# A change to a kernel

A Trainium2 kernel in raw Bass for eight cores. Each change is traced through the code before it is run; then its result is given, and at the end why.

## The inputs

From the reference program:

~~~python
D_MODEL = 1024
BATCH = 16
SEQ = 256
DEPTH = 2
DEC_BATCH = 4
DEC_SEQ = 1024
GRID_W = 64
GROUP_W = D_MODEL // 4
CONV_W = 31
CHUNK = 128
GMLP_HEADS = 4
GMLP_HD = GROUP_W // GMLP_HEADS
POOL_WINDOWS = (2, 4, 8, 16)
POOL_GROUPS = len(POOL_WINDOWS)
POOL_GW = GROUP_W // POOL_GROUPS
RET_HEADS = 4
RET_HD = GROUP_W // RET_HEADS
RET_CHUNK = 128
ROPE_BASE = 10000.0
D_FF = -(-8 * D_MODEL // (3 * 256)) * 256
IN_COLS = 11 * GROUP_W
EPS = 1e-6
F32 = jnp.float32
def setup_inputs(seed: int = 0) -> dict:
    key = jax.random.key(seed)
    ks = jax.random.split(key, 32)
    nrm = lambda k, shape, s: jax.random.normal(k, shape, F32) * s
    gam = 1.0 - 2.0 ** jnp.linspace(-5.0, -12.0, RET_HEADS, dtype=F32)
    logit = jnp.log(gam) - jnp.log1p(-gam)
    return {
        'x_prompt': nrm(ks[0], (BATCH, SEQ, D_MODEL), 1.0),
        'x_sample': nrm(ks[1], (DEC_BATCH, DEC_SEQ, D_MODEL), 1.0),
        'state_ret': nrm(ks[2], (DEC_BATCH, DEPTH, 2, RET_HEADS, RET_HD, RET_HD), 0.25),
        'c': nrm(ks[3], (DEC_BATCH, D_MODEL), 1.0),
        'c_ctx': nrm(ks[4], (D_MODEL,), 1.0),
        'w_ada': nrm(ks[5], (DEPTH, D_MODEL, 6 * D_MODEL), 0.5 * D_MODEL ** -0.5),
        'b_ada': nrm(ks[6], (DEPTH, 6 * D_MODEL), 0.02),
        'g_norm1': 1.0 + nrm(ks[7], (DEPTH, D_MODEL), 0.02),
        'g_norm2': 1.0 + nrm(ks[8], (DEPTH, D_MODEL), 0.02),
        'w_in': nrm(ks[9], (DEPTH, D_MODEL, IN_COLS), D_MODEL ** -0.5),
        'w_out': nrm(ks[10], (DEPTH, D_MODEL, D_MODEL), D_MODEL ** -0.5),
        'conv_dw': nrm(ks[11], (DEPTH, CONV_W, GROUP_W), CONV_W ** -0.5),
        'conv_b': nrm(ks[12], (DEPTH, GROUP_W), 0.02),
        'conv_ln_g': 1.0 + nrm(ks[13], (DEPTH, GROUP_W), 0.02),
        'conv_ln_b': nrm(ks[14], (DEPTH, GROUP_W), 0.02),
        'conv_pw': nrm(ks[15], (DEPTH, GROUP_W, GROUP_W), GROUP_W ** -0.5),
        'gmlp_ws': nrm(ks[16], (DEPTH, GMLP_HEADS, CHUNK, CHUNK), CHUNK ** -0.5),
        'gmlp_b': 1.0 + nrm(ks[17], (DEPTH, GMLP_HEADS, CHUNK), 0.02),
        'pool_w': nrm(ks[18], (DEPTH, POOL_GROUPS, POOL_GW, POOL_GW), POOL_GW ** -0.5),
        'pool_scale': 1.0 + nrm(ks[19], (DEPTH, GROUP_W), 0.02),
        'ret_decay': logit[None, None, :] + nrm(ks[20], (DEPTH, 2, RET_HEADS), 0.05),
        'w_ffn_in': nrm(ks[21], (DEPTH, D_MODEL, 2 * D_FF), D_MODEL ** -0.5),
        'w_ffn_out': nrm(ks[22], (DEPTH, D_FF, D_MODEL), D_FF ** -0.5),
        'g_final': 1.0 + nrm(ks[23], (D_MODEL,), 0.02),
    }
~~~

## The kernel

This version passes the check below. Parts that the changes do not touch are left out, as marked.

~~~python
import contextlib
import math
import numpy as np
import concourse.bass as bass
import concourse.mybir as mybir
from concourse.bass_utils import run_bass_kernel_spmd
F32 = mybir.dt.float32
BF16 = mybir.dt.bfloat16
ALU = mybir.AluOpType
AF = mybir.ActivationFunctionType
DEPTH = 2
DFF = 2816
EPS = 1e-6
FFN_ORDER = ([(j, half) for half in range(2) for j in range(4)] + [(j, half) for j in range(4, 22) for half in range(2)])
FIRST_MODS = (2, 3, 0, 1)
MODS = [(l, cc) for l in range(DEPTH) for cc in FIRST_MODS + tuple(range(4, 12))]
# ... lines 17 to 19 left out
NSLOT = 4
SLOTW = 4096
ACT_WORDS = 12416
ARENA_WORDS = 17792
POOL_W = (2, 4, 8, 16)
class Sig:
    def __init__(self, prog, name, step=1):
        self.sem = prog.stack.enter_context(prog.nc.semaphore(name))
        self.value = prog.counts.setdefault(name, {})
        self.final = prog.final
        self.step = step
        self.n = 0
    def mark(self, *key):
        self.n += self.step
        if self.final:
            assert self.value[key] == self.n, (key, self.n)
        else:
            assert key not in self.value, key
            self.value[key] = self.n
        return self.sem
    def at(self, *key):
        return self.value[key] if self.final else self.value.get(key, 1)
# ... lines 42 to 44 left out
class Arena:
# ... lines 46 to 53 left out
    def alloc(self, dtype, shape):
# ... lines 55 to 66 left out
        elif len(shape) == 4:
            ap = ap.rearrange("p (a b c) -> p a b c", a=shape[1], b=shape[2])
        elif len(shape) == 5:
# ... lines 70 to 110 left out
    add('Pm', 128)
    return off, cur
SPBF_OFF, NB = _spbf_layout()
class Ring:
    def __init__(self, prog, name, tiles):
        self.tiles = tiles
        self.order = prog.counts.setdefault(name + "_order", {})
        self.final = prog.final
        self.n = 0
        self.full = Sig(prog, name + "_full")
        self.by_act = Sig(prog, name + "_by_act")
        self.by_dve = Sig(prog, name + "_by_dve")
    def take(self, e, *key):
        if not self.final:
            self.order[key] = self.n
            self.order[self.n] = key
        assert self.order[key] == self.n
        before = self.order.get(self.n - len(self.tiles))
        self.n += 1
        if before is not None:
            reader = self.by_dve if before in self.by_dve.value else self.by_act
            e.wait_ge(reader.sem, reader.at(*before))
        return self.of(*key)
    def of(self, *key):
        return self.tiles[self.order.get(key, 0) % len(self.tiles)]
# ... lines 136 to 142 stand in the diff
                 (('ada', l, 8), 3), (('ada', l, 9), 0), (('gu', l), 3), (('wo', l, 0), 0), (('wo', l, 1), 1),
                 (('ffi', l, 0), 2), (('ada', l, 10), 3), (('ffi', l, 1), 3), (('ffi', l, 2), 0), (('ada', l, 11), 1), (('ffi', l, 3), 1)]
        for jj in range(4, 11):
            if l == 0 and jj < 8:
                names.append((('ada', 1, FIRST_MODS[jj - 4]), (jj + 2) % 4))
            names.append((('ffi', l, jj), (jj + 2) % 4))
        names += [(('ffo', l, i // 8, i % 8), (1 + i) % 4) for i in range(16)]
        order += [(name, (slot + l) % 4) for name, slot in names]
    return order
def _chunk_row(name):
    kind, l = name[0], name[1]
    per_layer = {k: n // 2 for k, n, _ in CHUNK_KINDS}[kind]
    return l * per_layer + (name[-1] if len(name) > 2 else 0)
def _chunk_view(name, s):
    kind = name[0]
    if kind in ('rk', 'rq', 'gu'):
        return s.rearrange("p (kt t c) -> p kt t c", kt=8, t=4)
    if kind == 'pool':
        return s[:, 0:2048].rearrange("p (kt c) -> p kt c", kt=8)
    if kind == 'dg':
        return s[:, 0:3968].rearrange("p (k c) -> p k c", k=31)
    if kind == 'ffi':
        return s.rearrange("p (kt two c) -> p kt two c", kt=8, two=2)
    if kind == 'ffo':
        return s[:, 0:2816].rearrange("p (j c) -> p j c", j=22)
    return s.rearrange("p (kt c) -> p kt c", kt=8)
def _emit(counts, final):
    nc = bass.Bass("TRN2", target_bir_lowering=False)
    dram_in = lambda n, s: nc.dram_tensor(n, s, F32, kind="ExternalInput").ap()
# ... lines 172 to 176 left out
    d_w = {kind: dram_in("w_" + kind, [n, 128, words]) for kind, n, words in CHUNK_KINDS}
    words_of = {kind: words for kind, _, words in CHUNK_KINDS}
    d_y = nc.dram_tensor("yT", [1024, 1024], F32, kind="ExternalOutput").ap()
    d_st = nc.dram_tensor("st", [2, 128, 1024], F32, kind="ExternalOutput").ap()
    with contextlib.ExitStack() as st:
        prog = Prog(nc, st, counts, final)
        T = lambda name, shape, dt: st.enter_context(nc.sbuf_tensor(name, shape, dt))
        xT = T("xT_sb", [128, 8, 1024], F32)
        hT = T("hT", [128, 8, 1024], BF16)
        yT = T("yTm", [128, 8, 1024], BF16)
        wring = T("wring", [128, NSLOT, SLOTW], BF16)
        arena_t = T("arena", [128, ARENA_WORDS], F32)
# ... lines 189 to 198 left out
        mod_l = [T("mod%d" % i, [128, 48], F32) for i in range(2)]
# ... lines 200 to 208 left out
        ps = [st.enter_context(nc.psum_tensor("ps%d" % i, [128, 512], F32)) for i in range(8)]
        blk = st.enter_context(nc.Block())
        HS = [slice(0, 512), slice(512, 1024)]
# ... lines 212 to 227 left out
        A = Arena(arena_t, ARENA_WORDS)
# ... lines 229 to 250 left out
        acc = A.alloc(F32, [128, 2, 1024])
        A.reset()
        act = A.alloc(BF16, [128, 22, 1024])
        sgt = A.alloc(F32, [128, 2, 512])
        assert A.off <= ACT_WORDS, A.off
        A.reset()
        s_gmlp = A.alloc(F32, [128, 2, 1024])
        sg = A.alloc(BF16, [128, 2, 1024])
        raw_w = raw.rearrange("p a b c -> p (a b c)")
        sigt = raw_w.bitcast(F32).rearrange("p (a b) -> p a b", a=2)
        am = raw_w.rearrange("p (a b) -> p a b", a=2)
        kept = yT[:, 0:2, :].rearrange("p a b -> p (a b)").bitcast(F32).rearrange("p (a b) -> p a b", a=4)
        dpb = yT[:, 4:6, :]
        qd = [yT[:, t, :] for t in (2, 3, 6, 7)]
        o_sb = ntmp.rearrange("p (t h) c -> p t h c", t=2)
        ob = sqb[:, 0:4, :].rearrange("p (t h) c -> p t h c", t=2)
        rso = rs_n
        big = Ring(prog, "big", ps[0:3])
        duo = Ring(prog, "duo", ps[3:5])
        turn = Ring(prog, "turn", ps[5:7])
        solo = Ring(prog, "solo", ps[7:8])
        sp_in = Sig(prog, "sp_in", 16)
        tab_in = Sig(prog, "tab_in", 16)
        sb_in = Sig(prog, "sb_in", 16)
        rope_in = Sig(prog, "rope_in", 16)
# ... lines 276 to 284 stand in the diff
        dec_act = Sig(prog, "dec_act")
        sq_done = Sig(prog, "sq_done")
        ln_done = Sig(prog, "ln_done")
        rs_done = Sig(prog, "rs_done")
        h_done = Sig(prog, "h_done")
        o_sq = Sig(prog, "o_sq")
        rso_done = Sig(prog, "rso_done")
        s_bf = Sig(prog, "s_bf")
        c_bf = Sig(prog, "c_bf")
# ... lines 294 to 299 stand in the diff
        mask_done = Sig(prog, "mask_done")
        sq_pair = Sig(prog, "sq_pair")
        n_done = Sig(prog, "n_done")
        modA_done = Sig(prog, "modA_done")
        mod_done = Sig(prog, "mod_done")
        hbd_zero = Sig(prog, "hbd_zero")
        qd_done = Sig(prog, "qd_done")
        s_scaled = Sig(prog, "s_scaled")
        s_step = Sig(prog, "s_step")
        o_norm = Sig(prog, "o_norm")
        y_ret = Sig(prog, "y_ret")
        pad_zero = Sig(prog, "pad_zero")
        h_edge = Sig(prog, "h_edge")
        c_norm = Sig(prog, "c_norm")
        pool_d = Sig(prog, "pool_d")
        x_final = Sig(prog, "x_final")
        pool_step = Sig(prog, "pool_step")
# ... lines 317 to 322 stand in the diff
            i = chunk_no[name]
            return slot_in[slot_of[i]].sem, slot_in[slot_of[i]].at(i)
        def state_before(i):
            if i == 0:
                return Sbuf[:, 0, :]
            return Sbuf[:, 1 + i // 2 % 2, :] if i % 2 else kept[:, i // 2 - 1, :]
# ... lines 329 to 336 stand in the diff
            for kt in range(8):
                for g in range(4):
                    ins = e.matmul(prow[g * 32:(g + 1) * 32, 0:128].rearrange("p (q j) -> p q j", q=4), lhsT=silu_c[:, kt, :],
                                   rhs=wv[:, kt, :, g, :], start=(kt == 0), stop=(kt == 7), tile_position=(0, g * 32), skip_group_check=True)
            ins.then_inc(duo.full.mark('mod', l, cc), 1)
        def pe_stats(e, l, w, half):
            pst = solo.take(e, 'stats', l, w, half)
            for kt in range(0, 8, 2):
                e.wait_ge(sq_pair.sem, sq_pair.at(l, w, half, kt))
                ins = e.matmul(pst[:], lhsT=ones_bf[:], rhs=sqb[:, kt, :], start=(kt == 0), stop=(kt == 6))
            ins.then_inc(solo.full.mark('stats', l, w, half), 1)
        def pe_project(e, wv_kt, l, w, half, *key, fine=False):
            pst = big.take(e, *key)
            if not fine:
                e.wait_ge(h_done.sem, h_done.at(l, w, half, 7))
            for kt in range(8):
                if fine:
                    e.wait_ge(h_done.sem, h_done.at(l, w, half, kt))
                ins = e.matmul(pst[:], lhsT=wv_kt(kt), rhs=hT[:, kt, HS[half]], start=(kt == 0), stop=(kt == 7))
            ins.then_inc(big.full.mark(*key), 1)
        def pe_rope(e, l, u):
            s, h, half = UNITS[u]
            e.wait_ge(big.by_dve.sem, big.by_dve.at('qk', l, s, h, half))
            ps2 = duo.take(e, 'rope', l, u)
            e.matmul(ps2[:], lhsT=ident, rhs=raw[:, 0, u % 2, :], start=True, stop=False)
            e.matmul(ps2[:], lhsT=Pm, rhs=raw[:, 1, u % 2, :], start=False, stop=True).then_inc(duo.full.mark('rope', l, u), 1)
        def pe_heads(e, l):
            for u, (s, h, half) in enumerate(UNITS):
                name = ('rk', l) if s == 0 else ('rq', l)
                if half == 0 and h == 0:
                    e.wait_ge(*w_here(name))
                wv = wview(name)
                pe_project(e, lambda kt: wv[:, kt, h, :], l, 0, half, 'qk', l, s, h, half, fine=(s == 0 and h == 0))
# ... lines 370 to 375 left out
                if u in (10, 13):
                    pe_mod(e, l, 4 + (u - 10) // 3)
            pe_rope(e, l, 15)
        def pe_pool_proj(e, l):
            wv = wview(('pool', l))
            e.wait_ge(*w_here(('pool', l)))
            for ti in range(2):
                for half in range(2):
                    pe_project(e, lambda kt: wv[:, kt, ti * 128:(ti + 1) * 128], l, 0, half, 'p', l, ti, half)
        def pe_key_transpose(e, l):
            e.wait_ge(duo.by_act.sem, duo.by_act.at('rope', l, 15))
            for h in range(4):
# ... lines 388 to 390 left out
                for c in range(8):
                    cs = slice(c * 128, (c + 1) * 128)
                    ins = e.transpose(out=pT[:, cs], in_=QK[:, 0, h, cs], identity=ident)
                ins.then_inc(turn.full.mark('tp', l, h), 1)
        def pe_values(e, l):
            wv = wview(('vv', l))
            e.wait_ge(*w_here(('vv', l)))
            for c in range(8):
                pst = big.take(e, 'vv', l, c)
                for kt in range(8):
                    ins = e.matmul(pst[:], lhsT=hT[:, kt, c * 128:(c + 1) * 128], rhs=wv[:, kt, :], start=(kt == 0), stop=(kt == 7))
# ... lines 402 to 415 left out
        def pe_conv_proj(e, l):
            cv = wview(('conv', l))
            e.wait_ge(*w_here(('conv', l)))
# ... lines 419 to 427 left out
        def pe_scores(e, l, c):
            cs = slice(c * 128, (c + 1) * 128)
            ps2 = [duo.take(e, 'att', l, c, d) for d in range(2)]
            for h in range(4):
                for d in range(2):
                    r = slice(d * 64, (d + 1) * 64)
                    ins = e.matmul(ps2[d][:, h * 128:(h + 1) * 128], lhsT=QK[r, 0, h, cs], rhs=QK[r, 1, h, cs], start=True, stop=True,
                                   tile_position=(d * 64, 0))
                    if h == 3:
                        ins.then_inc(duo.full.mark('att', l, c, d), 1)
        def pe_taps(e, l, c, part):
            ti, half = (c // 2) % 2, c // 4
            if c % 2 == 0 and part == 0:
                if c < 4:
                    e.wait_ge(*w_here(('dg', l, ti)))
# ... lines 443 to 445 left out
            dg = wview(('dg', l, ti))
            k0 = (c % 2) * 16 + part * 8
# ... lines 448 to 452 left out
        def pe_read_out(e, l, c):
            cs = slice(c * 128, (c + 1) * 128)
            oc = slice((c % 4) * 128, (c % 4 + 1) * 128)
# ... lines 456 to 458 left out
            e.wait_ge(duo.by_dve.sem, duo.by_dve.at('att', l, c, 1))
            for ti in range(2):
# ... lines 461 to 463 left out
                for part in range(3):
                    for hl in range(2):
                        h = 2 * ti + hl
                        v_h = vv[:, c, 256 + h * 64:256 + (h + 1) * 64]
                        lhsT, rhs = ((Sb[:, c, h, :], qd[h][:, cs]), (v_h, am[:, c % 2, h * 128:(h + 1) * 128]),
                                     (v_h, am[:, c % 2, 512 + h * 128:512 + (h + 1) * 128]))[part]
                        ins = e.matmul(psO[hl * 64:(hl + 1) * 64, oc], lhsT=lhsT, rhs=rhs, start=(part == 0), stop=(part == 2),
# ... lines 471 to 497 left out
        def pe_attention(e, l):
            pe_scores(e, l, 0)
            for c in range(8):
                pe_taps(e, l, c, 0)
                if c == 0:
                    pe_mod(e, l, 6)
                elif c == 4:
                    pe_c_mean(e, l, 0)
                elif c == 5:
                    pe_o_mean(e, l, 1, 0)
                elif c == 6:
# ... lines 509 to 512 left out
                if c == 2:
                    pe_mod(e, l, 7)
                elif c == 3:
                    pe_mod(e, l, 8)
                elif c == 4:
                    pe_o_mean(e, l, 0, 0)
                elif c == 5:
                    pe_c_var(e, l, 0)
                elif c == 6:
                    pe_o_var(e, l, 1, 0)
                    pe_mod(e, l, 9)
                pe_read_out(e, l, c)
        def pe_gate(e, l, ti, half):
            pst = duo.take(e, 'gate', l, ti, half)
# ... lines 527 to 531 left out
            ins.then_inc(duo.full.mark('gate', l, ti, half), 1)
# ... lines 533 to 537 left out
        def pe_gated(e, l):
            gu = wview(('gu', l))
            e.wait_ge(*w_here(('gu', l)))
# ... lines 541 to 565 left out
        def pe_out_proj(e, l):
            wv = [wview(('wo', l, hh)) for hh in range(2)]
            for half in range(2):
# ... lines 569 to 572 left out
                for ct in range(8):
                    if half == 0 and ct % 4 == 0:
                        e.wait_ge(*w_here(('wo', l, ct // 4)))
                    pst = big.take(e, 'wo', l, half, ct)
                    for kt in range(8):
                        ins = e.matmul(pst[:], lhsT=wv[ct // 4][:, kt, (ct % 4) * 128:(ct % 4 + 1) * 128], rhs=yT[:, kt, HS[half]],
# ... lines 579 to 582 left out
                    elif half == 0 and ct in (5, 6):
                        pe_pw(e, l, 1, ct - 5)
                    elif half == 1 and ct == 2:
                        pe_stats(e, l, 1, 0)
                    elif half == 1 and ct == 5:
                        pe_mod(e, l, 10)
        def pe_ffn(e, l):
            for n, (j, half) in enumerate(FFN_ORDER):
                wv = wview(('ffi', l, j // 2))
                cols = slice(j % 2 * 128, (j % 2 + 1) * 128)
                if j % 2 == 0 and half == 0:
                    e.wait_ge(*w_here(('ffi', l, j // 2)))
                pe_project(e, lambda kt: wv[:, kt, 0, cols], l, 1, half, 'G', l, j, half, fine=(j == 0))
                if n == 0:
                    pe_stats(e, l, 1, 1)
                pe_project(e, lambda kt: wv[:, kt, 1, cols], l, 1, half, 'Up', l, j, half, fine=(j == 0))
                if n == 6:
                    pe_mod(e, l, 11)
                elif l == 0 and n in (11, 15, 19, 23):
                    pe_mod(e, 1, FIRST_MODS[n // 4 - 2])
            for half in range(2):
                e.wait_ge(big.by_dve.sem, big.by_dve.at('Up', l, 21, half))
                for ct in range(8):
                    wv = wview(('ffo', l, half, ct))
                    e.wait_ge(*w_here(('ffo', l, half, ct)))
                    pst = big.take(e, 'ffo', l, half, ct)
                    for j in range(22):
                        ins = e.matmul(pst[:], lhsT=wv[:, j, :], rhs=act[:, j, HS[half]], start=(j == 0), stop=(j == 21))
                    ins.then_inc(big.full.mark('ffo', l, half, ct), 1)
                    if half == 1 and ct == 0:
                        pe_stats(e, l + 1, 0, 0)
        @blk.tensor
        def tensor(e):
            e.wait_ge(const_set.sem, const_set.at())
            pe_mod(e, 0, FIRST_MODS[0])
            pe_stats(e, 0, 0, 0)
            for cc in FIRST_MODS[1:]:
                pe_mod(e, 0, cc)
            for l in range(DEPTH):
                pe_heads(e, l)
                pe_pool_proj(e, l)
                pe_key_transpose(e, l)
                pe_values(e, l)
                pe_conv_proj(e, l)
                pe_attention(e, l)
                pe_gated(e, l)
                pe_out_proj(e, l)
                pe_ffn(e, l)
            pe_stats(e, 2, 0, 1)
        def x_ready(e, l, w, half, kt):
            if l == 0 and w == 0:
                e.wait_ge(x_in[half][kt].sem, x_in[half][kt].at())
            elif w == 1:
                e.wait_ge(big.by_dve.sem, big.by_dve.at('wo', l, half, kt))
            else:
                e.wait_ge(big.by_dve.sem, big.by_dve.at('ffo', l - 1, half, kt))
        def act_sq(e, l, w, half, kt):
            x_ready(e, l, w, half, kt)
            if half:
                e.wait_ge(solo.full.sem, solo.full.at('stats', l, w, 0))
            e.activation(out=sqb[:, kt, :], in_=xT[:, kt, HS[half]], func=AF.Square).then_inc(sq_done.mark(l, w, half, kt), 1)
        def act_rs(e, l, w, half):
            e.wait_ge(solo.full.sem, solo.full.at('stats', l, w, half))
            e.activation(out=rs_n[:, half, :], in_=solo.of('stats', l, w, half)[:], func=AF.Ln, bias=EPS, scale=1.0).then_inc(
                solo.by_act.mark('stats', l, w, half), 1)
            e.wait_ge(solo.by_act.sem, solo.by_act.at('stats', l, w, half))
            e.activation(out=rs_n[:, half, :], in_=rs_n[:, half, :], func=AF.Exp, scale=-0.5).then_inc(rs_done.mark(l, w, half), 1)
        def act_shift(e, l, w, half, kt):
# ... lines 651 to 653 left out
            e.activation(out=hT[:, kt, HS[half]], in_=ntmp[:, kt % 4, :], func=AF.Identity,
# ... lines 655 to 669 left out
        def act_heads(e, l):
            for u, (s, h, half) in enumerate(UNITS):
# ... lines 672 to 676 left out
                e.wait_ge(duo.full.sem, duo.full.at('rope', l, u))
                e.activation(out=QK[:, s, h, HS[half]], in_=duo.of('rope', l, u)[:], func=AF.Copy).then_inc(
                    duo.by_act.mark('rope', l, u), 1)
# ... lines 680 to 682 left out
        def act_pool_values(e, l):
            if l == 0:
                e.wait_ge(pad_zero.sem, pad_zero.at('p'))
            for ti in range(2):
                for half in range(2):
                    e.wait_ge(big.full.sem, big.full.at('p', l, ti, half))
                    e.activation(out=pp[:, ti, 2 * half:2 * half + 2, 8:264],
                                 in_=big.of('p', l, ti, half)[:].rearrange("p (s x) -> p s x", s=2), func=AF.Copy).then_inc(
                        big.by_act.mark('p', l, ti, half), 1)
            for c in range(8):
                e.wait_ge(big.full.sem, big.full.at('vv', l, c))
                e.activation(out=vv[:, c, :], in_=big.of('vv', l, c)[:], func=AF.Copy).then_inc(big.by_act.mark('vv', l, c), 1)
        def act_state(e, l, i):
# ... lines 696 to 701 left out
            for d in range(2):
                r = slice(d * 64, (d + 1) * 64)
                c = 7 - i if d else i
                e.activation(out=Sb[r, c, :, :], in_=src[r, :].rearrange("p (h x) -> p h x", h=4), func=AF.Copy,
# ... lines 706 to 723 left out
        def act_c_bf(e, l, half):
# ... lines 725 to 727 left out
            e.activation(out=lnb[:], in_=acc[:, :, HS[half]], func=AF.Copy).then_inc(c_bf.mark(l, half), 1)
# ... lines 729 to 733 left out
        def act_o_out(e, l, ti, half):
            e.wait_ge(turn.full.sem, turn.full.at('o', l, ti, half))
            e.activation(out=o_sb[:, ti, half, :], in_=turn.of('o', l, ti, half)[:], func=AF.Copy)
            e.activation(out=ob[:, ti, half, :], in_=turn.of('o', l, ti, half)[:], func=AF.Copy).then_inc(
# ... lines 738 to 765 left out
        def act_pw(e, l, half, to):
            e.wait_ge(solo.full.sem, solo.full.at('pw', l, half, to))
            e.wait_ge(st_out.sem, st_out.at(l))
            e.activation(out=yT[:, to, HS[half]], in_=solo.of('pw', l, half, to)[:], func=AF.Copy).then_inc(
                solo.by_act.mark('pw', l, half, to), 1)
        def act_pm(e, l, ti, half):
            e.wait_ge(turn.full.sem, turn.full.at('pm', l, ti, half))
            e.activation(out=yT[:, 4 + ti, HS[half]], in_=turn.of('pm', l, ti, half)[:], func=AF.Identity,
# ... lines 774 to 807 left out
        def act_norm2_front(e, l):
            for kt in range(8):
                act_sq(e, l, 1, 0, kt)
            act_rs(e, l, 1, 0)
            for kt in range(8):
                act_shift(e, l, 1, 0, kt)
                act_sq(e, l, 1, 1, kt)
        def act_ffn(e, l):
            for n, (j, half) in enumerate(FFN_ORDER):
                if n == 0:
                    act_rs(e, l, 1, 1)
                e.wait_ge(big.full.sem, big.full.at('G', l, j, half))
                if n >= 2:
                    e.wait_ge(big.by_dve.sem, big.by_dve.at('Up', l, *FFN_ORDER[n - 2]))
                e.activation(out=sgt[:, n % 2, :], in_=big.of('G', l, j, half)[:], func=AF.Silu).then_inc(
                    big.by_act.mark('G', l, j, half), 1)
                if n < 4:
                    act_shift(e, l, 1, 1, 2 * n)
                    act_shift(e, l, 1, 1, 2 * n + 1)
            if l == 0:
                act_decay(e, 1)
            for kt in range(8):
                act_sq(e, l + 1, 0, 0, kt)
            act_rs(e, l + 1, 0, 0)
            for kt in range(8):
# ... lines 833 to 840 stand in the diff
            e.activation(out=lgcol[:], in_=SP('rdcol'), func=AF.Exp, scale=-1.0)
            e.activation(out=lgb[:], in_=SP('rdb'), func=AF.Exp, scale=-1.0).then_inc(lg_exp.mark(), 1)
            e.wait_ge(lg_exp.sem, lg_exp.at())
            e.activation(out=lgcol[:], in_=lgcol[:], func=AF.Ln, bias=1.0)
            e.activation(out=lgb[:], in_=lgb[:], func=AF.Ln, bias=1.0).then_inc(lg_ln.mark(), 1)
# ... lines 846 to 852 stand in the diff
                act_heads(e, l)
                act_pool_values(e, l)
                act_conv_gate(e, l)
                act_attention(e, l)
                act_norm2_front(e, l)
                act_ffn(e, l)
            act_rs(e, 2, 0, 1)
        def dve_mod_fin(e, l, cc):
            e.wait_ge(duo.full.sem, duo.full.at('mod', l, cc))
            i = MODS.index((l, cc))
            if i >= 2:
                e.wait_ge(mod_done.sem, mod_done.at(*MODS[i - 2]))
            e.transpose(out=mod_t[:, i % 2, :], in_=duo.of('mod', l, cc)[:, 0:128]).then_inc(duo.by_dve.mark('mod', l, cc), 1)
            e.wait_ge(duo.by_dve.sem, duo.by_dve.at('mod', l, cc))
            e.tensor_tensor(out=mod_l[l][:, cc * 4:cc * 4 + 4], in0=mod_t[:, i % 2, :].rearrange("p (q j) -> p q j", q=4)[:, :, 0],
                            in1=spc('b_fm', 48 * l + cc * 4, 4), op=ALU.add).then_inc(mod_done.mark(l, cc), 1)
            if cc in (3, 9):
                w = cc // 9
                e.wait_ge(mod_done.sem, mod_done.at(l, cc))
                e.scalar_tensor_tensor(out=modA_l[l][:, 8 * w:8 * w + 8], in0=mod_l[l][:, 8 + 24 * w:16 + 24 * w], scalar=1.0,
                                       in1=spc('g2' if w else 'g1', 8 * l, 8), op0=ALU.add, op1=ALU.mult).then_inc(
                    modA_done.mark(l, w), 1)
        def dve_pairs(e, l, w, half, *kts):
            for kt in kts:
                e.wait_ge(sq_done.sem, sq_done.at(l, w, half, kt + 1))
# ... lines 878 to 892 left out
        def dve_decay(e, l):
            for d in range(2):
                for h in range(4):
                    hs = slice(h * 128, (h + 1) * 128)
# ... lines 897 to 901 left out
        def dve_heads(e, l):
            e.wait_ge(cs_in.sem, cs_in.at(l))
            for u, (s, h, half) in enumerate(UNITS):
# ... lines 905 to 914 left out
                if u in (10, 13):
                    dve_mod_fin(e, l, 4 + (u - 10) // 3)
# ... lines 917 to 945 left out
        def dve_pool_diff(e, l, ti):
            for gl, src in ((0, pA), (1, pB)):
                r = slice(gl * 64, (gl + 1) * 64)
# ... lines 949 to 995 left out
        def dve_ret_out(e, l, half):
            for ti in range(2):
                e.wait_ge(o_norm.sem, o_norm.at(l, ti, half))
                e.wait_ge(big.by_act.sem, big.by_act.at('sg', l, ti, half))
                e.tensor_tensor(out=yT[:, 6 + ti, HS[half]], in0=o_sb[:, ti, half, :], in1=sg[:, ti, HS[half]], op=ALU.mult).then_inc(
                    y_ret.mark(l, ti, half), 1)
        def dve_gate(e, l, ti, half):
            e.wait_ge(duo.full.sem, duo.full.at('gate', l, ti, half))
            e.tensor_tensor(out=s_gmlp[:, ti, HS[half]].rearrange("p (c i) -> p c i", c=4),
                            in0=duo.of('gate', l, ti, half)[:].rearrange("p (c i) -> p c i", c=4),
                            in1=spc('gb_tab', (l * 2 + ti) * 128, 128).unsqueeze(1).to_broadcast([128, 4, 128]),
                            op=ALU.add).then_inc(duo.by_dve.mark('gate', l, ti, half), 1)
        def dve_u(e, l, ti, half):
            e.wait_ge(big.full.sem, big.full.at('u', l, ti, half))
            e.wait_ge(duo.by_dve.sem, duo.by_dve.at('gate', l, ti, half))
            e.tensor_tensor(out=yT[:, 2 + ti, HS[half]], in0=big.of('u', l, ti, half)[:], in1=s_gmlp[:, ti, HS[half]], op=ALU.mult).then_inc(
                big.by_dve.mark('u', l, ti, half), 1)
        def dve_attention(e, l):
            e.wait_ge(mask_done.sem, mask_done.at(l, 'seg'))
            for c in range(8):
                for d in range(2):
                    e.wait_ge(duo.full.sem, duo.full.at('att', l, c, d))
                    e.tensor_tensor(out=am[:, c % 2, d * 512:(d + 1) * 512], in0=duo.of('att', l, c, d)[:], in1=dmaskT[:, d, :],
                                    op=ALU.mult).then_inc(duo.by_dve.mark('att', l, c, d), 1)
                if c == 0:
                    dve_mod_fin(e, l, 6)
                elif c == 1:
                    dve_pool_diff(e, l, 1)
                elif c == 3:
                    dve_mod_fin(e, l, 7)
                elif c == 4:
                    dve_mod_fin(e, l, 8)
                    dve_pool_diff(e, l, 0)
                elif c == 5:
                    dve_c_mean(e, l, 0)
                    dve_o_mean(e, l, 0, 0)
                elif c == 6:
                    dve_o_mean(e, l, 1, 0)
        def dve_gated(e, l):
            dve_c_norm(e, l, 0)
            dve_o_norm(e, l, 0)
            dve_mod_fin(e, l, 9)
# ... lines 1038 to 1049 left out
        def dve_out_proj(e, l):
            for ct in range(8):
# ... lines 1052 to 1054 left out
                elif ct == 3:
                    dve_o_norm(e, l, 1)
                elif ct == 4:
# ... lines 1058 to 1065 left out
            dve_mod_fin(e, l, 10)
# ... lines 1067 to 1071 left out
        def dve_ffn(e, l):
            for n, (j, half) in enumerate(FFN_ORDER):
                if n < 4:
                    dve_scale(e, l, 1, 1, 2 * n)
                    dve_scale(e, l, 1, 1, 2 * n + 1)
                e.wait_ge(big.full.sem, big.full.at('Up', l, j, half))
                e.wait_ge(big.by_act.sem, big.by_act.at('G', l, j, half))
                e.tensor_tensor(out=act[:, j, HS[half]], in0=big.of('Up', l, j, half)[:], in1=sgt[:, n % 2, :], op=ALU.mult).then_inc(
                    big.by_dve.mark('Up', l, j, half), 1)
                if n == 6:
                    dve_mod_fin(e, l, 11)
                elif l == 0 and n in (11, 15, 19, 23):
                    dve_mod_fin(e, 1, FIRST_MODS[n // 4 - 2])
            if l == 0:
                dve_decay(e, 1)
            for ct in range(8):
                dve_residual(e, l, 0, ct, 'ffo', 40)
                if ct % 2 and ct > 1:
                    dve_pairs(e, l + 1, 0, 0, ct - 3)
            dve_pairs(e, l + 1, 0, 0, 6)
            for ct in range(8):
                dve_residual(e, l, 1, ct, 'ffo', 40)
                if ct in (6, 7):
                    dve_pairs(e, l + 1, 0, 1, *((0, 2) if ct == 6 else (4, 6)))
                for kt in {1: (0, 1), 2: (2, 3), 3: (4, 5), 4: (6, 7)}.get(ct, ()):
                    if l == 0:
# ... lines 1098 to 1103 stand in the diff
            e.memset(ones_bf[:], 1.0 / 1024.0)
            e.memset(ones256[:], 1.0 / 256.0)
            e.memset(hbd[:], 0.0).then_inc(hbd_zero.mark(), 1)
            e.wait_ge(hbd_zero.sem, hbd_zero.at())
            e.memset(hbd[0:64, 0:64], 1.0 / 64.0)
            e.memset(hbd[64:128, 64:128], 1.0 / 64.0).then_inc(const_set.mark(), 1)
            e.memset(hcp[:], 0.0).then_inc(pad_zero.mark('h'), 1)
            e.memset(pp[:], 0.0).then_inc(pad_zero.mark('p'), 1)
            e.wait_ge(sp_in.sem, sp_in.at())
            e.wait_ge(lg_ln.sem, lg_ln.at())
            e.tensor_scalar(out=lgcol[:], in0=lgcol[:], scalar1=-1.0, scalar2=None, op0=ALU.mult)
# ... lines 1115 to 1124 stand in the diff
                dve_heads(e, l)
                dve_keys_queries(e, l)
                dve_conv_gate(e, l)
                dve_attention(e, l)
                dve_gated(e, l)
                dve_out_proj(e, l)
                dve_ffn(e, l)
            for kt in range(8):
                dve_final(e, 1, kt)
        def chunk_read(name):
            kind, l = name[0], name[1]
            if kind == 'ada':
                return duo.full.sem, duo.full.at('mod', l, name[2])
            last = {'rk': lambda: ('qk', l, 0, 3, 1), 'rq': lambda: ('qk', l, 1, 3, 1), 'pool': lambda: ('p', l, 1, 1),
                    'vv': lambda: ('vv', l, 7), 'conv': lambda: ('a1', l, 1, 1), 'dg': lambda: ('conv', l, name[2], 1),
                    'gu': lambda: ('u', l, 1, 1), 'wo': lambda: ('wo', l, 1, 4 * name[2] + 3),
                    'ffi': lambda: ('Up', l, 2 * name[2] + 1, 1), 'ffo': lambda: ('ffo', l) + name[2:]}[kind]()
            return big.full.sem, big.full.at(*last)
        def pool_load(e, i):
            name = chunks[i]
            n = words_of[name[0]]
# ... lines 1146 to 1151 stand in the diff
            e.wait_ge(big.by_act.sem, big.by_act.at('p', l, 1, 1))
            for ti in range(2):
                e.tensor_scalar(out=pp[:, ti, 1:4, 0:8], in0=pp[:, ti, 0:3, 256:264], scalar1=flag, scalar2=None,
                                op0=ALU.mult).then_inc(pool_step.mark(l, ti, 'e0'), 1)
                e.tensor_scalar(out=pp[:, ti, 0:3, 264:272], in0=pp[:, ti, 1:4, 8:16], scalar1=flag, scalar2=None,
                                op0=ALU.mult).then_inc(pool_step.mark(l, ti, 'e1'), 1)
        def pool_windows(e, l, ti):
            if ti:
                pool_edges(e, l)
            pv = pp[:, ti]
            if ti:
                e.wait_ge(pool_step.sem, pool_step.at(l, 1, 'e1'))
            else:
                e.wait_ge(pool_d.sem, pool_d.at(l, 1, 1))
            e.tensor_tensor(out=pA[:, :, 1:272], in0=pv[:, :, 1:272], in1=pv[:, :, 0:271], op=ALU.add).then_inc(
                pool_step.mark(l, ti, 2), 1)
            e.wait_ge(pool_step.sem, pool_step.at(l, ti, 2))
            e.tensor_tensor(out=pB[:, :, 2:271], in0=pA[:, :, 1:270], in1=pA[:, :, 3:272], op=ALU.add).then_inc(
                pool_step.mark(l, ti, 4), 1)
            e.wait_ge(pool_step.sem, pool_step.at(l, ti, 4))
            if ti:
                e.tensor_tensor(out=pA[:, :, 4:269], in0=pB[:, :, 2:267], in1=pB[:, :, 6:271], op=ALU.add).then_inc(
                    pool_step.mark(l, ti, 8), 1)
                e.wait_ge(pool_step.sem, pool_step.at(l, ti, 8))
                e.tensor_tensor(out=pB[:, :, 8:264], in0=pA[:, :, 4:260], in1=pA[:, :, 12:268], op=ALU.add).then_inc(
                    pool_step.mark(l, ti, 16), 1)
                e.wait_ge(pool_step.sem, pool_step.at(l, ti, 16))
            for gl, src in ((0, pA), (1, pB)):
                r = slice(gl * 64, (gl + 1) * 64)
                for side in range(2):
                    x = slice(8 + 248 * side, 16 + 248 * side)
                    ins = e.tensor_tensor(out=src[r, :, x], in0=src[r, :, x], in1=edge_tab[r, ti, :, side, :], op=ALU.mult)
                ins.then_inc(pool_step.mark(l, ti, 'edge', gl), 1)
        @blk.gpsimd
        def gpsimd(e):
# ... lines 1187 to 1198 stand in the diff
                if i in windows_after:
                    pool_windows(e, *windows_after[i])
        @blk.sync
        def sync(e):
            small_cols = SP32_OFF['gb_tab'][0]
            e.dma_start(out=sp[:, 0:small_cols], in_=d_sp[:, 0:small_cols]).then_inc(sp_in.mark(), 16)
            xTd = d_x.rearrange("(kt p) t -> p kt t", p=128)
# ... lines 1206 to 1212 stand in the diff
                e.dma_start(out=cs_t, in_=d_tabs.rearrange("p (a b) -> p a b", a=2)).then_inc(cs_in.mark(l), 16)
                if l == 0:
                    for kt in range(8):
# ... lines 1216 to 1221 stand in the diff
                e.dma_start(out=d_st[l].rearrange("p (a b) -> p a b", a=4), in_=kept).then_inc(st_out.mark(l), 16)
            yTd = d_y.rearrange("(kt p) t -> p kt t", p=128)
            for half in range(2):
                for kt in range(8):
                    e.wait_ge(x_final.sem, x_final.at(half, kt))
                    e.dma_start(out=yTd[:, kt, HS[half]], in_=xT[:, kt, HS[half]]).then_inc(y_out.mark(half, kt), 16)
            e.wait_ge(st_out.sem, st_out.at(DEPTH - 1))
            e.wait_ge(y_out.sem, y_out.at(1, 7))
    return nc
def build_program():
    counts = {}
    _emit(counts, final=False)
    return _emit(counts, final=True)
def _lay_out_weights(inp):
    f32 = np.float32
    ada = np.asarray(inp['w_ada'], f32).reshape(2, 8, 128, 12, 512).transpose(0, 3, 2, 1, 4)
    win = np.asarray(inp['w_in'], f32).reshape(2, 8, 128, 2816).transpose(0, 2, 1, 3)
    ret = win[..., 1280:].reshape(2, 128, 8, 6, 4, 64)
    wo = np.asarray(inp['w_out'], f32).reshape(2, 8, 128, 2, 512).transpose(0, 3, 2, 1, 4)
    ffi = np.asarray(inp['w_ffn_in'], f32).reshape(2, 8, 128, 2, 11, 256).transpose(0, 4, 2, 1, 3, 5)
    ffo = np.asarray(inp['w_ffn_out'], f32).reshape(2, 22, 128, 8, 128).transpose(0, 3, 2, 1, 4)
    dw = np.asarray(inp['conv_dw'], f32).reshape(2, 31, 2, 128)
    dg = np.zeros((2, 2, 128, 31, 128), f32)
    p = np.arange(128)
    dg[:, :, p, :, p] = dw.transpose(3, 0, 2, 1)
    parts = dict(ada=ada, rk=ret[:, :, :, (1, 3)].transpose(0, 1, 2, 4, 3, 5), rq=ret[:, :, :, (0, 2)].transpose(0, 1, 2, 4, 3, 5),
# ... lines 1248 to 1367 left out
def kernel(**inputs):
# ... lines 1369 to 1377 left out
    for core in range(4):
        y_prompt[4 * core:4 * core + 4] = np.asarray(r[core]['yT']).T.reshape(4, 256, 1024)
# ... lines 1380 to 1382 left out
    for core in range(4, 8):
        y_sample[core - 4] = np.asarray(r[core]['yT']).T
    return (y_prompt, y_sample, new_state)
~~~

## The check

Each version is built for the chip and then run in the instruction-level simulator with its race detector on. The run must end, and the outputs must be finite and agree with the reference within bounds. A version can fail by a data race, a semaphore race, a deadlock, NaN or inf, wrong values, a read of memory that it has not written, or a refusal by the build. The simulator fills memory that was never written with NaN and refuses most reads of bytes that still belong to an earlier tile.

## Change 1, to the kernel above

~~~diff
--- before.py
+++ after.py
@@ -136,7 +136,7 @@
 CHUNK_KINDS = (('ada', 24, 4096), ('rk', 2, 4096), ('rq', 2, 4096), ('pool', 2, 2048), ('vv', 2, 4096), ('conv', 2, 4096),
                ('dg', 4, 3968), ('gu', 2, 4096), ('wo', 4, 4096), ('ffi', 22, 4096), ('ffo', 16, 2816))
 def _chunk_order():
-    order = [(('ada', 0, cc), s) for s, cc in enumerate(FIRST_MODS)]
+    order = []
     for l in range(DEPTH):
         names = [(('rk', l), 0), (('rq', l), 1), (('ada', l, 4), 2), (('ada', l, 5), 3), (('pool', l), 2), (('vv', l), 3),
                  (('conv', l), 0), (('dg', l, 0), 1), (('dg', l, 1), 2), (('ada', l, 6), 3), (('ada', l, 7), 0),
@@ -276,9 +276,11 @@
         x_in = [[Sig(prog, "x_in%d_%d" % (half, kt), 16) for kt in range(8)] for half in range(2)]
         cs_in = Sig(prog, "cs_in", 16)
         s0_in = Sig(prog, "s0_in", 16)
+        f_in = [[Sig(prog, "f_in%d_%d" % (i, part), 16) for part in range(2)] for i in range(4)]
         slot_in = [Sig(prog, "slot_in%d" % s, 16) for s in range(NSLOT)]
         st_out = Sig(prog, "st_out", 16)
         y_out = Sig(prog, "y_out", 16)
+        f_act = Sig(prog, "f_act")
         silu_done = Sig(prog, "silu_done")
         lg_exp = Sig(prog, "lg_exp")
         lg_ln = Sig(prog, "lg_ln")
@@ -294,6 +296,7 @@
         c_sq = Sig(prog, "c_sq")
         rsc_done = Sig(prog, "rsc_done")
         hs_done = Sig(prog, "hs_done")
+        f_dve = Sig(prog, "f_dve")
         const_set = Sig(prog, "const_set")
         lg_done = Sig(prog, "lg_done")
         lg128_done = Sig(prog, "lg128_done")
@@ -317,6 +320,13 @@
         chunks = [name for name, _ in _chunk_order()]
         slot_of = [slot for _, slot in _chunk_order()]
         chunk_no = {name: i for i, name in enumerate(chunks)}
+        arena_bf = arena_t[:, 8192:12288].bitcast(BF16)
+        first_f = [t.rearrange("p (kt c) -> p kt c", kt=8) for t in (
+            arena_t[:, 0:4096], arena_t[:, 4096:8192], yT.rearrange("p a b -> p (a b)").bitcast(F32),
+            hT.rearrange("p a b -> p (a b)").bitcast(F32))]
+        first_b = [t.rearrange("p (kt c) -> p kt c", kt=8) for t in (
+            arena_bf[:, 0:4096], arena_bf[:, 4096:8192], wring[:, 3, :], wring[:, 2, :])]
+        KT = [slice(0, 4), slice(4, 8)]
         def wview(name):
             return _chunk_view(name, wring[:, slot_of[chunk_no[name]], :])
         def w_here(name):
@@ -329,8 +339,15 @@
         def step_done(l, i):
             return (turn.by_dve.sem, turn.by_dve.at('U', l, i // 2)) if i % 2 else (s_step.sem, s_step.at(l, i))
         def pe_mod(e, l, cc):
-            wv = wview(('ada', l, cc)).rearrange("p kt (q g j) -> p kt q g j", q=4, g=4)
-            e.wait_ge(*w_here(('ada', l, cc)))
+            if l == 0 and cc < 4:
+                i = FIRST_MODS.index(cc)
+                wv = first_b[i]
+                e.wait_ge(f_dve.sem, f_dve.at(i))
+                e.wait_ge(f_act.sem, f_act.at(i))
+            else:
+                wv = wview(('ada', l, cc))
+                e.wait_ge(*w_here(('ada', l, cc)))
+            wv = wv.rearrange("p kt (q g j) -> p kt q g j", q=4, g=4)
             if (l, cc) == (0, FIRST_MODS[0]):
                 e.wait_ge(silu_done.sem, silu_done.at())
             prow = duo.take(e, 'mod', l, cc)
@@ -833,8 +850,15 @@
                 if l == 0:
                     act_shift(e, 1, 0, 0, kt)
                 act_sq(e, l + 1, 0, 1, kt)
+        def act_first(e, i):
+            e.wait_ge(f_in[i][1].sem, f_in[i][1].at())
+            e.activation(out=first_b[i][:, KT[1]], in_=first_f[i][:, KT[1]], func=AF.Copy).then_inc(f_act.mark(i), 1)
         @blk.scalar
         def scalar(e):
+            for i in range(4):
+                for part in range(2):
+                    e.dma_start(out=first_f[i][:, KT[part]], in_=d_w['ada'][_chunk_row(('ada', 0, FIRST_MODS[i]))][:, part * 2048:(part + 1) * 2048],
+                                max_dma_last_dim=8192).then_inc(f_in[i][part].mark(), 16)
             e.wait_ge(sp_in.sem, sp_in.at())
             e.wait_ge(const_set.sem, const_set.at())
             e.activation(out=silu_c[:, :, 0], in_=SP('cvec'), func=AF.Silu).then_inc(silu_done.mark(), 1)
@@ -846,7 +870,10 @@
             for kt in range(8):
                 act_sq(e, 0, 0, 0, kt)
             act_rs(e, 0, 0, 0)
+            act_first(e, 0)
             act_decay(e, 0)
+            for i in (1, 2, 3):
+                act_first(e, i)
             for kt in range(8):
                 act_shift(e, 0, 0, 0, kt)
             for l in range(DEPTH):
@@ -1098,6 +1125,9 @@
                         dve_scale(e, 1, 0, 0, kt)
                     else:
                         dve_final(e, 0, kt)
+        def dve_first(e, i):
+            e.wait_ge(f_in[i][0].sem, f_in[i][0].at())
+            e.tensor_copy(out=first_b[i][:, KT[0]], in_=first_f[i][:, KT[0]]).then_inc(f_dve.mark(i), 1)
         @blk.vector
         def vector(e):
             e.memset(silu_c[:], 0.0)
@@ -1115,10 +1145,16 @@
             e.tensor_scalar(out=lgb[:], in0=lgb[:], scalar1=-1.0, scalar2=None, op0=ALU.mult).then_inc(lg_done.mark(), 1)
             e.wait_ge(lg_done.sem, lg_done.at())
             e.tensor_scalar(out=lg128[:], in0=lgcol[:], scalar1=128.0, scalar2=None, op0=ALU.mult).then_inc(lg128_done.mark(), 1)
+            dve_first(e, 0)
             dve_pairs(e, 0, 0, 0, 0, 2, 4, 6)
+            dve_first(e, 1)
             dve_decay(e, 0)
-            for cc in FIRST_MODS:
-                dve_mod_fin(e, 0, cc)
+            dve_mod_fin(e, 0, FIRST_MODS[0])
+            dve_first(e, 2)
+            dve_mod_fin(e, 0, FIRST_MODS[1])
+            dve_first(e, 3)
+            dve_mod_fin(e, 0, FIRST_MODS[2])
+            dve_mod_fin(e, 0, FIRST_MODS[3])
             for kt in range(8):
                 dve_scale(e, 0, 0, 0, kt)
             for l in range(DEPTH):
@@ -1146,6 +1182,8 @@
             before = [k for k in range(i) if slot_of[k] == slot_of[i]]
             if before:
                 e.wait_ge(*chunk_read(chunks[before[-1]]))
+            elif chunks[i][0] == 'ada':
+                e.wait_ge(duo.full.sem, duo.full.at('mod', 0, FIRST_MODS[3]))
             e.dma_start(out=wring[:, slot_of[i], 0:n], in_=d_w[name[0]][_chunk_row(name)], max_dma_last_dim=8192).then_inc(
                 slot_in[slot_of[i]].mark(i), 16)
         def pool_edges(e, l):
@@ -1187,12 +1225,12 @@
             windows_after = {chunk_no[('dg' if ti else 'ada', l, 1 if ti else 8)]: (l, ti) for l in range(DEPTH) for ti in range(2)}
             rope_cols = SPBF_OFF['ident'][0]
             for i in range(len(chunks)):
-                if i == 1:
-                    e.wait_ge(x_in[0][4].sem, x_in[0][4].at())
+                if i == 0:
+                    e.wait_ge(f_in[1][1].sem, f_in[1][1].at())
                 elif chunks[i] == ('rq', 0):
                     e.wait_ge(x_in[1][4].sem, x_in[1][4].at())
                 pool_load(e, i)
-                if i == 3:
+                if i == 0:
                     e.dma_start(out=sb[:, rope_cols:NB], in_=d_bf[:, rope_cols:NB]).then_inc(rope_in.mark(), 16)
                 elif chunks[i] == ('rq', 0):
                     e.dma_start(out=sb[:, 0:rope_cols], in_=d_bf[:, 0:rope_cols]).then_inc(sb_in.mark(), 16)
@@ -1206,7 +1244,7 @@
             for kt in range(8):
                 e.dma_start(out=xT[:, kt, HS[0]], in_=xTd[:, kt, HS[0]]).then_inc(x_in[0][kt].mark(), 16)
             e.dma_start(out=sp[:, small_cols:NS], in_=d_sp[:, small_cols:NS]).then_inc(tab_in.mark(), 16)
-            e.wait_ge(*w_here(('ada', 0, FIRST_MODS[3])))
+            e.wait_ge(f_in[3][1].sem, f_in[3][1].at())
             for l in range(DEPTH):
                 if l:
                     e.wait_ge(hs_done.sem, hs_done.at(l - 1, 1, 1))
@@ -1216,6 +1254,8 @@
                         e.dma_start(out=xT[:, kt, HS[1]], in_=xTd[:, kt, HS[1]]).then_inc(x_in[1][kt].mark(), 16)
                 if l:
                     e.wait_ge(big.full.sem, big.full.at('ffo', l - 1, 1, 7))
+                else:
+                    e.wait_ge(duo.full.sem, duo.full.at('mod', 0, FIRST_MODS[3]))
                 e.dma_start(out=Sbuf[:, 0, :], in_=d_s0[:, l, :]).then_inc(s0_in.mark(l), 16)
                 for i in (1, 3, 5, 7):
                     e.wait_ge(*step_done(l, i))
~~~

### Trace

1. The diff, hunk by hunk.
   - `order = []`: the four first `ada` chunks leave the weight ring.
   - Signals `f_in[4][2]` (step 16), `f_act` and `f_dve` are added.
   - `first_f`: arena words 0:4096 and 4096:8192, then `yT`, then `hT`, all seen as fp32. `first_b`: arena words 8192:12288 as bf16 in two halves, then `wring` slots 3 and 2.
   - `pe_mod`: the first four mods read `first_b[i]` behind `f_dve.at(i)` and `f_act.at(i)`.
   - `act_first` is added. The ACT queue issues eight DMAs, runs `act_first(0)` after `act_rs(0,0,0)`, and runs 1 to 3 after `act_decay(0)`.
   - `dve_first` is added and interleaved with pairs, decay and mod_fin.
   - `pool_load`: an `ada` chunk on an unused slot waits for the fourth first mod.
   - gpsimd: one wait is retargeted to `f_in[1][1]`, and the rope load follows chunk 0.
   - sync: waits for `f_in[3][1]`, and before the layer 0 `Sbuf` load waits for the fourth first mod.

2. Shapes and legality. One `ada` chunk has 4096 fp32 words per partition. `yT` and `hT` hold 8 * 1024 bf16, which is 4096 fp32 words, so `first_f[2]` and `first_f[3]` fit. `first_b[0]` takes 4096 bf16 of the 8192 in 4096 arena words. `KT[part]` covers 4 * 512 = 2048 words, matching `part * 2048:(part + 1) * 2048`. The loads go fp32 to fp32 from the ACT queue, so no cast is asked of that queue; the Trainium skill's DMA page ties casting to GpSimd. The casts are an ACT Copy and a DVE copy, SBUF to SBUF, both legal. Nothing is refused here.

3. Who writes `first_b[0]` before PE reads it? `dve_first(0)` writes kt 0:4 and marks `f_dve` = 1; `act_first(0)` writes kt 4:8 and marks `f_act` = 1. The matmul loop reads kt 0 to 7 behind both waits. Coverage is complete for i = 0, and the same for i = 1 to 3 with values 2, 3, 4.

4. Semaphore values. Each `f_in[i][part]` gets one DMA and reaches 16, so no two loads in flight share one. `f_act` marks come in ACT order 0, 1, 2, 3, and `f_dve` marks in DVE order 0, 1, 2, 3. The counts are clean.

5. Can ring slots 2 and 3 be overwritten while they serve as `first_b`? Chunk order now begins rk (slot 0), rq (1), ada 4 (2), ada 5 (3). The last two have an empty `before`, so they take `elif chunks[i][0] == 'ada'` and wait for `duo.full` at `('mod', 0, FIRST_MODS[3])`, which PE marks after reading `first_b[3]`. That is closed for both slots. rk and rq use slots 0 and 1, which `first_b` does not touch.

6. Is `hT` overwritten while `first_f[3]` is still read? `act_shift(0,0,0,kt)` follows `act_first(3)` on ACT. On DVE, `dve_scale(0,0,0,kt)`, which produces the `ntmp` that the shift reads, follows `dve_mod_fin(0, FIRST_MODS[3])`. That one waits on the PE mod that needs `f_dve` = 4. The wait lines inside `act_shift` are left out; nothing printed shows an overlap.

7. Are the engines' waits acyclic at the start? The unchanged PE body is `e.wait_ge(const_set...)`, `pe_mod(e, 0, FIRST_MODS[0])`, `pe_stats(e, 0, 0, 0)`, then the other three mods. The first `pe_mod` has i = 0 and now needs `f_dve` >= 1 and `f_act` >= 1 before any matmul.

8. `f_dve` = 1 is reachable: before `dve_first(0)` DVE runs memsets, then waits for `sp_in` and `lg_ln`, then scales `lgcol`/`lgb`. `lg_ln` comes from ACT's early Exp and Ln, which wait for `sp_in` and `const_set`. `const_set` is marked by the earlier memsets. `dve_first(0)` itself needs only `f_in[0][0]` = 16. DVE then enters `dve_pairs(0,0,0,...)`, which waits for `sq_done`.

9. `f_act` = 1 needs `act_first(0)`. ACT's order is the DMAs, Silu, Exp, Ln, eight `act_sq(e, 0, 0, 0, kt)`, `act_rs(e, 0, 0, 0)`, then `act_first(e, 0)`. The squares wait only for `x_in[0][kt]`, since half is 0, so ACT gets through them. `act_rs` opens with `e.wait_ge(solo.full.sem, solo.full.at('stats', l, w, half))` for (0, 0, 0).

10. Who marks `solo.full` `('stats', 0, 0, 0)`? Only `pe_stats(0, 0, 0)`, through `ins.then_inc(solo.full.mark('stats', l, w, half), 1)`. It is the first mark, so ACT waits for 1 and the count starts at 0. On PE, `pe_stats` stands behind `pe_mod(e, 0, FIRST_MODS[0])`, which is held at `f_act` >= 1. The circle: PE waits for `f_act` = 1; ACT must pass `act_rs` to reach that mark; `act_rs` waits for `solo.full` = 1; PE marks it only after the mod that is held.

11. Can anything break the circle? `f_act` has one marker, `act_first`, called at i = 0 only after `act_rs(e, 0, 0, 0)`. Each engine walks its own instruction stream, and PE's reorder in the Trainium skill's TensorE page only pulls weight loads ahead; it does not carry a matmul past an unmet wait of the stream. DVE cannot help: `dve_pairs` finishes and marks `sq_pair`, but `pe_stats` is not reached. In the earlier version the first `pe_mod` waited for a ring DMA and `silu_done`, both independent of `act_rs`, so no such circle existed there.

12. Remaining places. The `Sbuf` load at layer 0 has a new wait for the last first mod, which closes any overlap with the staging area there. `cs_t` is loaded behind `f_in[3][1]` only; its address is in left-out lines, but its layer 1 reload during layer 0 must survive the FFN's writes of `act`, which puts it outside words 0:11264. gpsimd and sync waits on `f_in` depend only on DMAs issued at the head of the ACT queue, so they add no edge to the circle.

13. Weighing. Nothing before the circle shows a race on the printed lines: the early DMAs fill regions whose first other users come behind the mods. The circle between PE and ACT holds on every schedule, before the first matmul, whatever the DMA timing. The forecast is that the run stops with PE at `f_act` and ACT at `solo.full`, both for ever.

Verdict before the run: it deadlocks (chance of passing: 3 in 100).

### Result

The version deadlocked.

~~~text
DeadlockException: Deadlock detected!
simulate(): machine quiescent with 5 timeline(s) still parked — deadlock:
  Core 0: PE waits for ACT, ACT waits for PE.
  Core 0: PE is stuck at I-48 (EventSemaphore, just before kernel.py:356): f_act (Sem148) is 0 and must be >= 1. ACT I-6023 (Activation, kernel.py:855) would add 1, but comes 5 instructions after I-6018, where ACT is stuck; 3 more instructions would add to it.
  Core 0: ACT is stuck at I-6018 (EventSemaphore, just before kernel.py:663): solo_full (Sem109) is 0 and must be >= 1. PE I-89 (Matmult, kernel.py:363) would add 1, but comes 41 instructions after I-48, where PE is stuck; 41 more instructions would add to it.
  Core 0: SP is stuck at I-8558 (EventSemaphore, just before kernel.py:1259): duo_full (Sem103) is 0 and must be >= 4. PE I-81 (Matmult, kernel.py:356) would add 1, but comes 33 instructions after I-48, where PE is stuck; 95 more instructions would add to it.
  Core 0: PL is stuck at I-8298 (EventSemaphore, just before kernel.py:1187): duo_full (Sem103) is 0 and must be >= 4. PE I-81 (Matmult, kernel.py:356) would add 1, but comes 33 instructions after I-48, where PE is stuck; 95 more instructions would add to it.
  Core 0: DVE is stuck at I-7077 (EventSemaphore, just before kernel.py:925): dec_act (Sem152) is 0 and must be >= 1. ACT I-6026 (Activation, kernel.py:680) would add 1, but comes 8 instructions after I-6018, where ACT is stuck; 17 more instructions would add to it.
~~~

## Trying a fix

Steps 9 and 10 found this circle: PE waits for `f_act` >= 1 and ACT for `solo_full` >= 1. `act_first(e, 0)` must come before `act_rs(e, 0, 0, 0)` on ACT; SP, PL and DVE only wait behind the two. Moving `pe_stats` instead would reorder PE.

~~~diff
--- before.py
+++ after.py
@@ -870,6 +870,6 @@
             for kt in range(8):
                 act_sq(e, 0, 0, 0, kt)
+            act_first(e, 0)
             act_rs(e, 0, 0, 0)
-            act_first(e, 0)
             act_decay(e, 0)
             for i in (1, 2, 3):
~~~

`act_first(e, 0)` needs only its own load, so `f_act` reaches 1, the first mod runs and `pe_stats` releases `act_rs`. The mark order stays 0 to 3. DVE's `dve_first(2)` and `dve_first(3)` each follow a mod that does not need them, so no second circle shows. The risk left is an overlap of arena words 0:12288 with a tile whose address is left out; the layer 1 reuse during the FFN makes that unlikely. Chance of passing: 88 in 100.

The patched version passed the check.

The run confirms that the circle is gone and that no second one or reported race follows; it was not run on a chip. The patch cures the fault and keeps every staged load and cast. It gives up casting `first_b[0]` after `act_rs(e, 0, 0, 0)`, which now follows it. The try's "must come before" is too strong: putting `pe_stats(e, 0, 0, 0)` ahead of the first `pe_mod` would also break the circle.

## Why change 1 failed

The rule comes from the code: an engine passes the waits of its stream in order, so a mark that stands behind a wait cannot feed the work that this wait depends on. Before the change the first `pe_mod` waited for a ring load and `silu_done`, and ACT marks `silu_done` ahead of `act_rs`.

A chip would hang too (not run): the code itself makes each wait depend on the other, and the Trainium skill's hang page lists unsatisfiable semaphore waits as a usual cause.

The trace in hindsight. Step 10 decided it, with step 9 giving ACT's order and step 11 excluding a way out.

Step 8's order holds: DVE got past `dve_first(0)`, the pairs and `dve_first(1)`, and stopped in `dve_decay` on `dec_act`, beyond the pairs that step 11 said would finish.

Steps 6 and 12 rested on left-out lines: the waits inside `act_shift`, and the address of `cs_t`, which step 12 inferred. The deadlock came before the accesses in `act_shift`. SP had already issued the layer 0 load of `cs_t`, but PE had read none of the staged weights and ACT had cast none, so the failing run settles neither step in full. The patched version keeps the same lines there and the detector reported nothing, which says nothing of the chip.

To carry over. When a producer moves onto an engine's own stream, as these casts moved to ACT, list the waits ahead of the new mark on that engine and check that none is fed, directly or through another engine, by the consumer after its new wait.
